# A change to a kernel

A Trainium2 kernel in raw Bass. Each change is traced through the code before it is run; then its result is given, and at the end why.

## The inputs

From the reference program:

~~~python
D_MODEL = 1024
BATCH = 1
SEQ = 512
DEPTH = 1
CTX_LEN = 256
GRID_W = 64
EPS = 1e-6
HEAD_DIM = 64
ROPE_THETA = 10000.0
ATT_HEADS = 8
ATT_KV_HEADS = 2
ATT_GROUP = ATT_HEADS // ATT_KV_HEADS
WINDOW = 128
ATT_BLOCK = 128
ATT_Q_W = ATT_HEADS * HEAD_DIM
ATT_KV_W = ATT_KV_HEADS * HEAD_DIM
SSM_HEADS = 8
SSM_HEAD_DIM = 64
SSM_INNER = SSM_HEADS * SSM_HEAD_DIM
SSM_GROUPS = 2
SSM_STATE = 64
SSM_CONV = 3
SSM_CHUNK = 128
SSM_BC_W = SSM_GROUPS * SSM_STATE
SSM_XBC_W = SSM_INNER + 2 * SSM_BC_W
DT_MIN = 0.001
DT_MAX = 0.1
FNET_GROUPS = 8
FNET_GROUP_DIM = 64
FNET_WIDTH = FNET_GROUPS * FNET_GROUP_DIM
SCONV_WIDTH = 512
SCONV_K = 3
N_BRANCHES = 4
BRANCH_W = 512
IN_SIZES = (ATT_Q_W, ATT_KV_W, ATT_KV_W, SSM_INNER, SSM_XBC_W, 2 * SSM_HEADS, FNET_WIDTH, 3 * SCONV_WIDTH)
IN_PROJ_W = sum(IN_SIZES)
N_EXPERTS = 32
N_EXPERT_GROUPS = 8
EXPERTS_PER_GROUP = N_EXPERTS // N_EXPERT_GROUPS
TOP_K = 2
D_EXPERT = 512
EXPERT_BLOCK = 128
~~~

The reference program's inputs, by name, type and shape:

~~~text
x: float32 [1, 512, 1024]
c: float32 [1, 1024]
ctx: float32 [1, 256, 1024]
c_ctx: float32 [1024]
norm1_w: float32 [1, 1024]
norm2_w: float32 [1, 1024]
w_ada: float32 [1, 1024, 6144]
b_ada: float32 [1, 6144]
w_in: float32 [1, 1024, 4112]
attn_sink: float32 [1, 8]
ssm_conv_w: float32 [1, 3, 768]
ssm_conv_b: float32 [1, 768]
ssm_dt_bias: float32 [1, 2, 8]
ssm_a_log: float32 [1, 2, 8]
ssm_d: float32 [1, 8]
ssm_norm_w: float32 [1, 512]
sconv_w: float32 [1, 3, 512]
w_gate: float32 [1, 1024, 4096]
b_gate: float32 [1, 4096]
w_branch: float32 [1, 4, 512, 1024]
w_o: float32 [1, 1024, 1024]
w_router: float32 [1024, 32]
router_bias: float32 [32]
moe_w1: float32 [1, 32, 1024, 512]
moe_w3: float32 [1, 32, 1024, 512]
moe_w2: float32 [1, 32, 512, 1024]
final_norm_w: float32 [1024]
~~~

## The kernel

This version passes the check below. Parts that the changes do not touch are left out, as marked.

~~~python
from contextlib import ExitStack
import numpy as np
import concourse.bass as bass
from concourse import mybir
F32 = mybir.dt.float32
FR = mybir.dt.float32r
I32 = mybir.dt.int32
U32 = mybir.dt.uint32
ALU = mybir.AluOpType
ACT = mybir.ActivationFunctionType
AX = mybir.AxisListType
P = 128
D, KD = 1024, 8
S, NCH = 512, 4
# ... lines 15 to 18 left out
NE, NG, EPG = 32, 8, 4
BLK = 128
SLOTS = 3
MAXH = 2 * S // (BLK // 2 + 1)
MAXU = SLOTS * MAXH
UNIT = 4096
# ... lines 25 to 27 left out
HALF = BLK // 2
NTAB = 2 * (MAXU + 6)
UM = 3 * NTAB
UM_N = UM + 5
EARLY = 2
E0 = NE // 2
VD = P + 16
NCOS = S // 2 + 1
C_ID, C_LE, C_GE, C_LT, C_GT, C_ONE, C_PERM, C_BD, C_MASK = 0, 128, 256, 384, 512, 640, 768, 896, 1152
# ... lines 37 to 41 left out
R_DTB, R_ALOG, R_D, R_SINK, R_RB, R_IE, R_IG, R_IB, R_IH = 0, 16, 32, 40, 48, 80, 112, 120, 248
R_N = 376
MIX_ORDER = (3, 2, 0, 1)
def timeline():
# ... lines 46 to 92 left out
    for i, n in enumerate(MIX_ORDER):
        if i == 3:
            t += [x for x in ssm if x]
            ssm = []
        for d in range(8):
# ... lines 98 to 104 stand in the diff
    if k in ("xbc", "xbcc"):
        return "xbc", s[1]
    if k in ("k", "kc"):
        return (k[0],)
# ... lines 109 to 134 left out
def bank_plan(steps):
    used, plan, rot = {}, {}, 0
    for s in steps:
# ... lines 138 to 141 left out
        elif k in ("gate", "proj", "O"):
# ... lines 143 to 147 left out
        elif k == "h2tr":
            b = 3 + s[1] % 2 * 2
        elif k in ("V", "T"):
            b = 5
        elif k in ("xtr", "btr", "F", "ytr"):
            b = 3 + s[1] % 2 * 4
        elif k in ("G", "y") and s[1] >= 2:
# ... lines 155 to 157 left out
        elif k == "ssq2" or s == ("mod", 0):
# ... lines 159 to 163 left out
        elif k in ("ynorm", "macc", "zk", "rtk", "dt"):
            continue
        elif k == "mr":
            b = 4 + s[1]
        elif k == "z":
            b = 3 + s[1]
        elif k == "rt":
# ... lines 171 to 180 stand in the diff
        plan[s] = (b, used[b])
        if k == "S" and len(head(2 * s[1])[3]) > 4:
            used[2] = used.get(2, 0) + 1
            plan["S5", s[1]] = (2, used[2])
# ... lines 185 to 197 left out
class Tally:
    def __init__(self, eng):
        self.eng, self.count, self.last = eng, {}, None
    def __call__(self, sem, value=None):
        n = self.count.get(sem.name, 0) + 1 if value is None else value
        self.count[sem.name] = n
        self.last = (sem, n)
        return sem, 1
# ... lines 206 to 209 left out
def build(nc, xT, ctxT, adaw, stream, consts, cossin, dft, cols, rows, wv, wrt, umap, wa, wb, w2, h2d, ybuf, gfin, out):
    ctx = ExitStack()
    BASE = 16512
    def at(name, off, shape, dt=F32):
        return nc.alloc_sbuf_tensor_at(name, shape, dt, offset=BASE + off)
# ... lines 215 to 267 left out
    CT = at("CT", 193728, [P, C_N])
# ... lines 269 to 272 left out
    RW = at("RW", o, [P, R_N]); o += up(R_N * 4)
    gf_at = [o]
    rsx = at("rsx", o, [P, S]); macc = [at("macc0", o, [P, S]), at("macc1", 170176, [P, S])]; mtmp = at("mtmp", o, [P, S]); o += up(2048)
    mods = at("mods", o, [P, 48, 2]); o += up(384)
# ... lines 277 to 290 left out
    ering = at("ering", 0, [P, SLOTS, 3, UNIT])
    sqs = at("sqs", 98304, [P, 4, S])
    hA = at("hA", 131072, [P, KD, S])
    h2t = at("h2t", 114688, [P, NCH, D])
    m0 = SLOTS * 3 * UNIT * 4
    dg = at("dg", 106496, [P, D])
    Xr = at("Xr", 177344, [P, KD, NCH, P])
    G2 = at("G2", 193728 + C_MASK * 4, [P, S])
    gfr = [at("gfr0", gf_at[0], [P, S]), at("gfr1", gf_at[1], [P, S])]
    WR = at("WR", m0, [P, KD, NE]); m0 += 1024
    um = at("um", m0, [P, UM_N]); m0 += up(UM_N * 4)
    ru = at("ru", m0, [P, 2]); m0 += 32
    vrow = at("vrow", m0, [P, 2, NTAB]); m0 += up(2 * NTAB * 4)
    swk = at("swk", m0, [P, KD, NE]); g16 = at("g16", m0, [P, 4, NCH, 16]); m0 += 1024
    swv = at("swv", m0, [P, NE]); m0 += 128
    rst = at("rst", m0, [P, 2, NCH]); m0 += 32
    lg = at("lg", m0, [P, NCH, NE]); m0 += 512
    both = at("both", m0, [P, 2, NCH, NE]); sel = at("sel", m0, [P, NCH, NE]); m0 += 512
    selm = at("selm", m0, [P, NCH, NE]); m0 += 512
    oh = at("oh", m0, [P, 2, NCH, NE]); m0 += 1024
    asg = at("asg", m0, [P, NCH, NE]); m0 += 512
    w32 = at("w32", m0, [P, NCH, NE]); m0 += 512
    w32b = at("w32b", m0, [P, NCH, NE]); m0 += 512
    g8 = at("g8", m0, [P, 6, NCH, 8]); m0 += 768
    sml = at("sml", m0, [P, 16, NCH]); m0 += 256
    cnt = at("cnt", m0, [P, 4, NE]); m0 += 512
    ucat = at("ucat", m0, [P, 4, 2 * NE]); m0 += 1024
    slotf = at("slotf", m0, [P, 2, NCH]); m0 += 32
    wts = at("wts", m0, [P, 2, NCH]); m0 += 32
    bex = at("bex", m0, [P, 2 * NE]); m0 += 256
# ... lines 321 to 327 stand in the diff
    tabt = at("tabt", m0, [P, NTAB], U32); m0 += up(NTAB * 4)
# ... lines 329 to 335 stand in the diff
    at_ = [at(f"at_{h}", m0 + 1024 * h, [P, S // 2]) for h in range(2)]; m0 += 2048
    assert m0 <= 177344, m0
    gat = at("gat", 0, [P, 2, NCH, D])
    fin = at("fin", 32768, [P, NCH, D])
    sq3 = at("sq3", 49152, [P, D])
    orow = at("orow", 53248, [P, NCH, D])
    rs3 = at("rs3", 69632, [P, 3, NCH])
    psum = ctx.enter_context(nc.psum_tensor("psum", [P, 8, 512], F32))
    def bk(b, n=1):
        return psum[:, b:b + n, :].rearrange("p b n -> p (b n)")
    steps = timeline()
    plan = bank_plan(steps)
    full = [ctx.enter_context(nc.semaphore(f"bank_full{i}")) for i in range(8)]
    empty = [ctx.enter_context(nc.semaphore(f"bank_read{i}")) for i in range(8)]
    def sem(name):
        return ctx.enter_context(nc.semaphore(name))
    x_in, c_in, const_in, cs_in, dft_in, small_in = map(sem, "x_in c_in const_in cs_in dft_in small_in".split())
    tile_in = [sem(f"tile_in{i}") for i in range(RING)]
    ada_tile = [sem(f"ada_tile{i}") for i in range(2)]
    ada_in = [sem(f"ada_in{i}") for i in range(4)]
    hi_ready, lo_ready, hhi_ready, hlo_ready, zk_done, mhi_ready, mlo_ready = map(
        sem, "hi_ready lo_ready hhi_ready hlo_ready zk_done mhi_ready mlo_ready".split())
    wv_in, macc_ready, sum_ready = sem("wv_in"), sem("macc_ready"), sem("sum_ready")
    x_again, wr_in, um_in = sem("x_again"), sem("wr_in"), sem("um_in")
    dve_c, act_c, pool_c = sem("dve_chain"), sem("act_chain"), sem("pool_chain")
    sq_ready, silu_e, sil_ready = map(sem, "sq_ready silu_e sil_ready".split())
    hm_ready, h_ready, padz = map(sem, "hm_ready h_ready padz".split())
    conv_done, tanh_done, xbc_ready, rope_ready = map(sem, "conv_done tanh_done xbc_ready rope_ready".split())
    dt_abs, dt_exp, dta_ready, ea_ready, wdd_ready, cds_ready = map(sem, "dt_abs dt_exp dta_ready ea_ready wdd_ready cds_ready".split())
    z_tanh, fodd_ready = sem("z_tanh"), sem("fodd_ready")
    smax_ready, exp_done, prob_ready = sem("smax_ready"), sem("exp_done"), sem("prob_ready")
    xdd_ready, am_ready, xd_ready = map(sem, "xdd_ready am_ready xd_ready".split())
    m_ready, gm_ready, y_done, ysq_done, ystd, ynorm_done = map(sem, "m_ready gm_ready y_done ysq_done ystd ynorm_done".split())
    bhi_ready, blo_ready = sem("bhi_ready"), sem("blo_ready")
    gate_done, merge_done = sem("gate_done"), sem("merge_done")
    xt_full, xs_ready, h_full, sig_ready, a1_done, act_ready = [
# ... lines 372 to 378 stand in the diff
    fin_ready, xrow_full, xrow_ready, gf_in, dg_ready, std3, out_ready, out_done, lg_ready, slot_ready = map(
        sem, "fin_ready xrow_full xrow_ready gf_in dg_ready std3 out_ready out_done lg_ready slot_ready".split())
    sq2_ready, ha_ready, sum2_ready, half_ready = map(sem, "sq2_ready ha_ready sum2_ready half_ready".split())
    sq7_ready, swk_ready, rst_ready = map(sem, "sq7_ready swk_ready rst_ready".split())
    rexp, asg_ready, pa_ready, bex_ready, oneb_ready, route_done = map(
        sem, "rexp asg_ready pa_ready bex_ready oneb_ready route_done".split())
# ... lines 385 to 392 left out
    for i_, s_ in enumerate(steps):
        x_ = tile_of(s_)
# ... lines 395 to 426 left out
    def job_full(eng, s):
        b, n = plan[s]
        eng.wait_ge(full[b], n)
    def job_read(eng, s):
        b, n = plan[s]
        eng.wait_ge(empty[b], n)
    def claim(eng, s):
        b, n = plan[s]
        if n > 1:
            eng.wait_ge(empty[b], n - 1)
        return b
# ... lines 438 to 443 left out
    def _(sp):
        sp.dma_start(QC[:, :], cols).then_inc(small_in, 16)
        sp.dma_start(RW[:, :], rows).then_inc(small_in, 16)
# ... lines 447 to 481 left out
        def early(u, k):
            sp.dma_start(ering[:, u, k, :], weights[k][E0 + u]).then_inc(w_in[u][k], 16)
        def chosen(j, k, e):
            sp.dma_start(ering[:, j, k, :], weights[k][bass.ds(e, 1), :, :].rearrange("a p n -> (a p) n")
                         ).then_inc(w_in[j][k], 16)
# ... lines 487 to 494 left out
        for c in range(NCH):
            job_read(sp, ("h2tr", c))
            sp.dma_start(h2d[c * P:(c + 1) * P, :], h2t[:, c, :]).then_inc(h2_out, 16)
        job_full(sp, ("bexp",))
        sp.wait_ge(route_done, 1)
        job_full(sp, ("g2",))
# ... lines 501 to 508 stand in the diff
        with sp.Fori(0, ROUNDS) as i:
            for j in range(SLOTS):
                u = i * SLOTS + j + SLOTS
                with sp.If(u < n):
                    e = sp.value_load(brow[0:1, bass.ds(u, 1)], min_val=0, max_val=NE - 1)
                    for k in range(3):
                        if k < 2:
                            sp.wait_ge(w13_free, i * SLOTS + j + 1)
                        else:
                            sp.wait_ge(y_full[0], i * SLOTS + j + 1)
                        chosen(j, k, e)
        nh = sp.value_load(nbk[0:1, 0:1], min_val=0, max_val=MAXU)
        for h, last in enumerate((n, nh)):
            sp.wait_ge(y_out[h], last * 16 + 16)
            sp.sem_inc(rows_home, 1)
# ... lines 524 to 531 left out
    def _(pe):
        def mm(out, lhsT, rhs, start, stop):
            return nc.tensor.matmul(out, lhsT, rhs, start=start, stop=stop)
        ID = CT[:, C_ID:C_ID + P]
        def three(out, w_hi, w_lo, h_hi, h_lo, start, stop):
# ... lines 537 to 542 stand in the diff
                o = (4 * u + j) * 2
                ins = mm(bk(0)[:, o:o + 2], modrow[:, u, j * P:j * P + P], QC[:, Q_SUM:Q_SUM + 2], True, True)
            return ins
        def split_there(x):
            pe.wait_ge(hi_ready, split_index[x] + 1)
            pe.wait_ge(lo_ready, split_index[x] + 1)
        def project(s, cols, x, ctx_side):
            b = claim(pe, s)
# ... lines 551 to 555 left out
            return ins.then_inc(full[b], 1)
        for s in steps:
            k0 = s[0]
            if k0 in ("ssq", "ssqc"):
                if k0 == "ssq":
                    pe.wait_ge(const_in, 16)
                b = claim(pe, s)
                pe.wait_ge(sum_ready, 1 if k0 == "ssq" else 2)
                if k0 == "ssq":
                    ins = mm(bk(b), CT[:, C_ONE:C_ONE + P], sq[:, 0, :], True, True)
                else:
                    for i in range(2):
                        ins = mm(bk(b)[:, 0:SC], CT[:, C_ONE:C_ONE + P], sq[:, KD, i * SC:i * SC + SC], i == 0, i == 1)
                ins.then_inc(full[b], 1)
            elif k0 == "mod" and s[1]:
                b = claim(pe, s)
                pe.wait_ge(macc_ready, 4 * s[1])
                for j in range(4):
                    ins = mm(bk(b)[:, 2 * j:2 * j + 2], macc[s[1] % 2][:, j * P:j * P + P], CT[:, C_ONE:C_ONE + 2], True, True)
                ins.then_inc(full[b], 1)
            elif k0 == "mr":
                b = claim(pe, s)
# ... lines 578 to 587 left out
                ins.then_inc(full[b], 1)
            elif k0 == "mod":
                to_columns(3).then_inc(full[0], 1)
# ... lines 591 to 600 left out
            elif k0 in ("v", "vc"):
# ... lines 602 to 608 left out
                ins.then_inc(full[b], 1)
            elif k0 == "zk":
                split_there(s)
                hi, lo = hi_place(s), lo_place(s)
                for c in range(NCH):
# ... lines 614 to 618 left out
                    if s[1] == 3:
                        ins.then_inc(full[b], 1)
                if s[1] < 3:
                    ins.then_inc(zk_done, 1)
            elif k0 == "rot":
                b = claim(pe, s)
                job_read(pe, ("k",) if s[1] == 0 else ("q", s[1] - 1))
                mm(bk(b), CT[:, C_PERM:C_PERM + P], ropet[:, s[1] % 2, :], True, True).then_inc(full[b], 1)
            elif k0 == "dec":
# ... lines 628 to 634 left out
                ins.then_inc(full[b], 1)
            elif k0 == "xtr":
# ... lines 637 to 641 left out
                ins.then_inc(full[b], 1)
            elif k0 == "btr":
# ... lines 644 to 647 left out
                ins.then_inc(full[b], 1)
            elif k0 == "V":
# ... lines 650 to 657 left out
                ins.then_inc(full[b], 1)
            elif k0 == "F":
# ... lines 660 to 667 left out
                ins.then_inc(full[b], 1)
            elif k0 == "st":
# ... lines 670 to 678 left out
                ins.then_inc(full[b], 1)
            elif k0 == "G":
# ... lines 681 to 683 left out
                mm(bk(b)[:, 0:P], xbcT[g * 64:g * 64 + 64, 4, o:o + P], xbcT[g * 64:g * 64 + 64, 5, o:o + P],
                   True, True).then_inc(full[b], 1)
            elif k0 == "seg":
# ... lines 687 to 690 left out
                mm(bk(b), CT[:, m:m + P], Am[:, d, :], True, True).then_inc(full[b], 1)
            elif k0 == "yoff":
# ... lines 693 to 699 left out
                ins.then_inc(full[b], 1)
            elif k0 == "y":
# ... lines 702 to 709 left out
                ins.then_inc(full[b], 1)
            elif k0 == "ytr":
# ... lines 712 to 716 left out
                ins.then_inc(full[b], 1)
            elif k0 == "S":
# ... lines 719 to 724 left out
                for i, c in enumerate(keys):
# ... lines 726 to 733 left out
                    if i == 3:
                        ins.then_inc(full[plan[s][0]], 1)
                    if i == 4:
                        ins.then_inc(full[plan["S5", p][0]], 1)
            elif k0 == "T":
# ... lines 739 to 745 left out
                ins.then_inc(full[b], 1)
            elif k0 == "O":
# ... lines 748 to 757 left out
                ins.then_inc(full[b], 1)
# ... lines 759 to 761 left out
            elif k0 == "proj":
# ... lines 763 to 782 left out
                ins.then_inc(full[b], 1)
            elif k0 == "wo":
# ... lines 785 to 794 left out
                ins.then_inc(full[b], 1)
            elif k0 == "ssq2":
# ... lines 797 to 799 left out
                for c in range(NCH):
                    for q in (0, KD - 1):
                        ins = mm(bk(b)[:, 2 * c:2 * c + 2], sqs[:, sq_tile(q), c * P:c * P + P], CT[:, C_ONE:C_ONE + 2], q == 0, q > 0)
                ins.then_inc(full[b], 1)
            elif k0 == "sw":
                b = claim(pe, s)
                pe.wait_ge(swk_ready, 1)
                for k in range(KD):
                    ins = mm(bk(b)[:, 0:NE], CT[:, C_ONE:C_ONE + P], swk[:, k, :], k == 0, k == KD - 1)
                ins.then_inc(full[b], 1)
            elif k0 == "rtk":
                k = s[1]
                b = claim(pe, ("rt",)) if k == 0 else plan[("rt",)][0]
# ... lines 813 to 816 left out
                for c in range(NCH):
                    ins = mm(bk(4 + c)[:, 0:NE], hA[:, k, c * P:c * P + P], WR[:, k, :], k == 0, k == KD - 1)
                if k == KD - 1:
                    ins.then_inc(full[b], 1)
            elif k0 == "h2tr":
                b = claim(pe, s)
                c = s[1]
                if c == 0:
                    job_read(pe, ("rt",))
                for k in range(KD):
                    ins = nc.tensor.transpose(bk(b, 2)[:, k * P:k * P + P], hA[:, k, c * P:c * P + P], ID)
                ins.then_inc(full[b], 1)
            elif k0 == "g2":
                b = claim(pe, s)
                pe.wait_ge(dg_ready, 1)
                for q in range(2):
                    ins = mm(bk(b)[q * HALF:q * HALF + HALF, :], CT[:, C_ONE:C_ONE + HALF], dg[:, q * S:q * S + S], True, True)
                ins.then_inc(full[b], 1)
            elif k0 == "cnt":
                b = claim(pe, s)
                pe.wait_ge(asg_ready, 1)
                ones = CT[:, C_ONE:C_ONE + P]
                rank = bk(b)[:, NE:NE + NCH * NE]
                mm(rank, CT[:, C_LT:C_LT + P], asg[:, :, :].rearrange("p c n -> p (c n)"), True, False)
# ... lines 841 to 846 stand in the diff
                mm(bk(b)[0:1, 0:P], bec[:, 0:1], ID, True, True).then_inc(full[b], 1)
            elif k0 == "tab":
                b = claim(pe, s)
                for i in range(8):
# ... lines 851 to 905 stand in the diff
                        with pe.If(i < nh):
                            up_and_gate(1, j, i + 1, here)
# ... lines 908 to 915 stand in the diff
                    down(0, j, u + 1, here)
        for c in range(NCH):
            b = 2 + c % 2 * 2
            if c >= 2:
                pe.wait_ge(xrow_ready, c - 1)
            for k in range(KD):
                ins = nc.tensor.transpose(bk(b, 2)[:, k * P:k * P + P], H[:, k, c * P:c * P + P], ID)
            ins.then_inc(xrow_full, 1)
    @block.scalar
    def _(act):
# ... lines 926 to 930 left out
        A(ea[:, :], RW[:, R_ALOG:R_ALOG + 16], ACT.Exp).then_inc(*t(ea_ready))
# ... lines 932 to 944 left out
        for s in steps:
# ... lines 946 to 949 left out
            if k0 in ("ssq", "ssqc"):
# ... lines 951 to 953 left out
                A(out[:, :], bk(b)[:, 0:n], ACT.Sqrt, scale=1.0 / D, bias=QC[:, Q_EPS:Q_EPS + 1]).then_inc(*t(empty[b], plan[s][1]))
# ... lines 955 to 958 left out
            elif s == ("mod", 0):
                for w, dst in enumerate((Hx, hcx)):
                    for k in range(KD):
                        act.wait_ge(hm_ready, w * KD + k + 1)
                        A(dst[:, k, :], dst[:, k, :], ACT.Identity, bias=mods[:, k, w:w + 1]).then_inc(*t(h_ready))
# ... lines 964 to 1121 left out
            elif k0 == "ssq2":
                b, _n = plan[s]
                job_full(act, s)
                A(rst[:, 0, :], bk(b)[:, 0:8].rearrange("p (c t) -> p c t", t=2)[:, :, 0], ACT.Sqrt, scale=1.0 / D,
                  bias=QC[:, Q_EPS:Q_EPS + 1]).then_inc(*t(empty[b], plan[s][1]))
            elif k0 == "h2tr":
# ... lines 1128 to 1130 left out
                A(h2t[:, s[1], :], bk(b, 2), ACT.Copy, scale=rst[:, 1, s[1]:s[1] + 1]).then_inc(*t(empty[b], plan[s][1]))
            elif k0 == "g2":
                b, _n = plan[s]
                job_full(act, s)
                A(G2[:, :], bk(b), ACT.Copy).then_inc(*t(empty[b], plan[s][1]))
            elif k0 == "rt":
# ... lines 1137 to 1139 left out
            elif k0 == "tab":
                act.wait_ge(oneb_ready, 1)
                for i in range(8):
                    A(oneb[:, i, :], oneb[:, i, :], ACT.Copy, scale=QC[:, Q_DST + i:Q_DST + i + 1]).then_inc(*t(tab_ready))
        HB, AT, YB = [bk(2), bk(3)], [bk(4), bk(5)], [bk(6), bk(7)]
        def sigma(h, count):
            act.wait_ge(h_full[h], count)
            A(sg[h][:, :], HB[h][:, 0:S // 2], ACT.Sigmoid).then_inc(sig_ready[h], 1)
        def act_columns(h, count):
            act.wait_ge(at_full[h], count)
            A(at_[h][:, :], AT[h][:, 0:S // 2], ACT.Copy).then_inc(at_ready[h], 1)
        sigma(0, 1)
# ... lines 1152 to 1163 stand in the diff
                with act.If(u + 1 < n):
                    sigma(0, u + 2)
        for c in range(NCH):
            act.wait_ge(xrow_full, c + 1)
            A(Xr[:, :, c, :], bk(2 + c % 2 * 2, 2).rearrange("p (k n) -> p k n", k=KD), ACT.Copy).then_inc(xrow_ready, 1)
        A(sqw[:, :], QC[:, Q_EPS:Q_EPS + 1], ACT.Sqrt).then_inc(*t(act_c))
        for c in range(NCH):
# ... lines 1171 to 1174 left out
            A(rs3[:, 1, c:c + 1], rs3[:, 0, c:c + 1], ACT.Sqrt, scale=1.0 / D, bias=QC[:, Q_EPS:Q_EPS + 1]).then_inc(*t(std3))
    @block.vector
    def _(v):
        t = Tally(v)
        V_ = nc.vector
        def link(ins):
            ins.then_inc(*t(dve_c))
            t.settle()
        def TT(out, a, b, op):
            return V_.tensor_tensor(out, a, b, op)
# ... lines 1185 to 1206 left out
                                    ALU.mult).then_inc(*t(xbc_ready))
        def norm_probs(h):
            W = len(head(h)[3]) * P
            v.wait_ge(exp_done, 2 * h + 2)
# ... lines 1211 to 1216 stand in the diff
            v.wait_ge(sq_ready, first + 1)
            for k in range(first + 1, last):
                v.wait_ge(sq_ready, k + 1)
                ins = TT(sq[:, first, :], sq[:, first, :], sq[:, k, :], ALU.add)
# ... lines 1221 to 1224 left out
        for s in steps:
# ... lines 1226 to 1230 left out
            if k0 in ("ssq", "ssqc", "ssq2"):
                job_read(v, s)
                if k0 == "ssq2":
# ... lines 1234 to 1240 left out
            elif k0 == "sw":
                v.wait_ge(wr_in, 16)
                link(V_.memset(pa[:, 0, :], 0.0))
                link(V_.memset(pa[:, 0, E0:E0 + EARLY], -float(HALF) / P))
                link(V_.memset(ucat[:, 3, :], 0.0))
                link(V_.memset(ucat[:, 3, NE:NE + 1], float(EARLY)))
                TT(dg[:, :].rearrange("p (k n) -> p k n", k=KD), CT[:, C_ID:C_ID + P].unsqueeze(1).to_broadcast([P, KD, P]),
                   hb(mods[:, 40:48, 0], P), ALU.mult).then_inc(*t(dg_ready))
                TT(swk[:, :, :], WR[:, :, :], hb(mods[:, 24:32, 0], NE), ALU.mult).then_inc(*t(swk_ready))
                job_full(v, s)
                V_.tensor_copy(swv[:, :], bk(b)[:, 0:NE]).then_inc(*t(empty[b], plan[s][1]))
            elif s == ("mod", 0):
                job_full(v, s)
                TT(mods[:, 0:16, :], bk(b)[:, 0:32].rearrange("p (j w) -> p j w", w=2),
# ... lines 1255 to 1426 left out
            elif k0 == "seg":
# ... lines 1428 to 1431 left out
                TT(e3, e3, Gm[:, d, :].unsqueeze(1).to_broadcast([P, 4, P]), ALU.mult).then_inc(*t(m_ready))
            elif k0 == "yoff":
# ... lines 1434 to 1437 left out
                TT(y4, bk(b).rearrange("p (d h n) -> p d h n", d=2, h=4),
                   e4.unsqueeze(3).to_broadcast([P, 2, 4, HD]), ALU.mult).then_inc(*t(empty[b], plan[s][1]))
# ... lines 1440 to 1501 left out
            elif k0 == "rt":
# ... lines 1503 to 1511 left out
                link(TT(sel[:, :, :], lg[:, :, :], RW[:, R_RB:R_RB + NE].unsqueeze(1).to_broadcast([P, NCH, NE]), ALU.add))
# ... lines 1513 to 1522 left out
                def first_max(out, x, iota, tmp, sm):
                    n = x.shape[2]
                    link(V_.tensor_reduce(sm, x, AX.X, ALU.max))
                    link(TT(tmp, x, sm.unsqueeze(2).to_broadcast([P, NCH, n]), ALU.is_equal))
                    link(V_.scalar_tensor_tensor(tmp, tmp, -1000.0, iota.unsqueeze(1).to_broadcast([P, NCH, n]),
                                                 ALU.mult, ALU.add))
                    link(V_.tensor_reduce(sm, tmp, AX.X, ALU.min))
                    link(TT(out, tmp, sm.unsqueeze(2).to_broadcast([P, NCH, n]), ALU.is_equal))
                first_max(g8[:, 3], g8[:, 0], RW[:, R_IG:R_IG + 8], g8[:, 1], sml[:, 0])
# ... lines 1532 to 1534 left out
                def flat(x):
                    return x.rearrange("p c g -> p (c g)").unsqueeze(2).to_broadcast([P, NCH * 8, 4])
                link(TT(m4, s4, flat(g8[:, 3]), ALU.mult))
                link(TT(m4, m4, flat(g8[:, 4]), ALU.add))
                first_max(oh[:, 0], selm[:, :, :], RW[:, R_IE:R_IE + NE], w32[:, :, :], sml[:, 1])
                link(V_.scalar_tensor_tensor(selm[:, :, :], oh[:, 0], -1.0e31, selm[:, :, :], ALU.mult, ALU.add))
                first_max(oh[:, 1], selm[:, :, :], RW[:, R_IE:R_IE + NE], w32[:, :, :], sml[:, 1])
                TT(asg[:, :, :], oh[:, 0], oh[:, 1], ALU.add).then_inc(*t(asg_ready))
                t.settle()
                for c in range(NCH):
                    t.settle()
# ... lines 1546 to 1551 stand in the diff
                link(V_.tensor_scalar(hv, C[:, 0, :], float(HALF), None, ALU.is_gt))
                for q in range(1, S // BLK):
                    link(V_.scalar_tensor_tensor(hv, C[:, 0, :], float(q * BLK + HALF), hv, ALU.is_gt, ALU.add))
                link(V_.tensor_scalar(C[:, 1, :], hv, float(BLK), None, ALU.mult))
                link(TT(lt, C[:, 0, :], C[:, 1, :], ALU.is_gt))
# ... lines 1557 to 1562 left out
                link(V_.tensor_scalar(bex[:, :], ucat[:, 1, :], ru[:, 0:1], None, ALU.is_le))
                V_.tensor_reduce(bec[:, 0:1], bex[:, :], AX.X, ALU.add).then_inc(*t(bex_ready))
                link(TT(ucat[:, 2, :], ucat[:, 1, :], ucat[:, 0, :], ALU.subtract))
                hs, ls = ucat[:, 2, 0:NE], ucat[:, 2, NE:2 * NE]
                link(TT(C[:, 2, :], ls, hs, ALU.subtract))
# ... lines 1568 to 1578 stand in the diff
                link(TT(w32b[:, :, cols_], w32b[:, :, cols_], sdt[:, :, :], ALU.subtract))
                V_.scalar_tensor_tensor(w32b[:, :, :], w32b[:, :, :], float(BLK), rk, ALU.mult, ALU.add).then_inc(*t(empty[b], plan[s][1]))
                job_read(v, s)
                job_full(v, ("bexp",))
                link(V_.tensor_copy(brow[0:1, :], bk(plan[("bexp",)][0])[0:1, 0:P]))
# ... lines 1584 to 1586 left out
                link(V_.tensor_scalar(sde[0:1, 2:3], nh_[0:1, :], 1.0, float(SLOTS), ALU.max, ALU.mult))
                TT(nbk[0:1, 1:2], sde[0:1, 2:3], n_, ALU.max).then_inc(*t(route_done))
                def over_experts(x):
                    link(TT(both[:, :, :, :], oh[:, :, :, :], x.unsqueeze(1).to_broadcast([P, 2, NCH, NE]), ALU.mult))
                    return both[:, :, :, :].rearrange("p k c n -> p (k c) n")
                link(V_.tensor_reduce(slotf[:, :, :].rearrange("p k c -> p (k c)"), over_experts(w32b[:, :, :]), AX.X, ALU.add))
                sf = slotf[:, :, :].rearrange("p k c -> p (k c)")
                link(V_.tensor_copy(bpi[:, 0], sf))
                link(V_.tensor_scalar(bpi[:, 1], bpi[:, 0], HALF.bit_length() - 1, None, ALU.arith_shift_right))
                link(V_.tensor_copy(bpf[:, 1], bpi[:, 1]))
# ... lines 1597 to 1602 stand in the diff
                link(TT(vrow[:, 0], vrow[:, 0], vrow[:, 1], ALU.subtract))
                TT(oneb[:, :, :], vrow[:, 0].unsqueeze(1).to_broadcast([P, 8, NTAB]),
                   hb(bpf[:, 1], NTAB), ALU.is_equal).then_inc(*t(oneb_ready))
                link(V_.tensor_reduce(wts[:, :, :].rearrange("p k c -> p (k c)"), over_experts(lg[:, :, :]), AX.X, ALU.add))
                link(TT(sml[:, 2], wts[:, 0, :], wts[:, 1, :], ALU.add))
                link(V_.reciprocal(sml[:, 2], sml[:, 2]))
# ... lines 1609 to 1654 stand in the diff
        def rows_sum(c):
            v.wait_ge(gat_in[c], 16)
            v.wait_ge(xrow_ready, c + 1)
            f = fin[:, c, :].rearrange("p (k n) -> p k n", k=KD)
# ... lines 1659 to 1662 left out
        def rows_norm(c):
# ... lines 1664 to 1667 left out
            for q in range(2):
                o = slice(q * S, q * S + S)
# ... lines 1670 to 1677 left out
    def _(g_):
        t = Tally(g_)
        G_ = nc.gpsimd
        def hb(ap, n):
            return ap.unsqueeze(2).to_broadcast([P, ap.shape[1], n])
        seg_i = 0
        for s in steps:
            k0 = s[0]
            t.settle()
            if k0 == "st":
                d, k = s[1:]
                c = st_chunk[d][k]
                if s == ("st", 0, 0):
                    g_.wait_ge(wdd_ready, 1)
                    job_read(g_, ("z", 3))
# ... lines 1693 to 1698 left out
            elif k0 == "seg":
                c, g, d = s[1:]
                if (c, g) == (0, 0):
                    job_full(g_, ("F", 3))
                    g_.wait_ge(rope_ready, 5)
# ... lines 1704 to 1709 left out
                if g == 0:
                    if c:
                        job_full(g_, ("y", c - 1, 1))
# ... lines 1713 to 1715 left out
        g_.wait_ge(merge_done, 32)
        for h in range(2):
            G_.memset(xr[h][:, :], 0.0).then_inc(*t(xr_zero))
# ... lines 1719 to 1721 left out
        def gather_at(h, at_rows):
            g_.sem_inc(idx_used, 1)
            G_.indirect_dma_start(out=xr[h][:, :], out_offset=None, in_=token_half,
                                  in_offset=bass.IndirectOffsetOnAxis(ap=at_rows, axis=0),
                                  bounds_check=2 * S - 1, oob_is_err=False).then_inc(xr_in[h], 16)
        def gather(h, col, count):
            G_.tensor_copy(idx[:, h:h + 1], tabt[:, col]).then_inc(idx_ready[h], 1)
            g_.wait_ge(idx_ready[h], count - 1)
            gather_at(h, idx[:, h:h + 1])
        def scatter(h, rows_):
            g_.sem_inc(idx_used, 1)
            G_.indirect_dma_start(out=row_half, in_=rows_[:, :], in_offset=None,
                                  out_offset=bass.IndirectOffsetOnAxis(ap=idx[:, 2 + h:3 + h], axis=0),
                                  bounds_check=4 * S - 1, oob_is_err=False).then_inc(y_out[h], 16)
        def rows_home_at(h, col, count):
            g_.wait_ge(y_read[h], count)
            G_.tensor_copy(idx[:, 2 + h:3 + h], tabd[:, col]).then_inc(idx_ready[2 + h], 1)
            g_.wait_ge(idx_ready[2 + h], count)
            scatter(h, ysb[h])
        for h in range(2):
            G_.tensor_copy(idx[:, 2 + h:3 + h], QC[:, Q_DUMP:Q_DUMP + 1]).then_inc(idx_ready[2 + h], 1)
            g_.wait_ge(idx_ready[2 + h], 1)
            scatter(h, xr[h])
        for h in range(2):
            g_.wait_ge(y_out[h], 16)
# ... lines 1747 to 1774 stand in the diff
    ctx.close()
def constants():
    p, f = np.arange(P)[:, None], np.arange(P)[None, :]
    perm = np.zeros((P, P))
# ... lines 1779 to 1803 left out
def kernel(**inputs):
# ... lines 1805 to 1813 left out
    w_in = a["w_in"][0]
# ... lines 1815 to 1838 left out
        elif kind in ("bg", "cg", "sx"):
# ... lines 1840 to 1861 left out
        _np.zeros((P, 1), _np.float32), _np.arange(P, dtype=_np.float32)[:, None],
# ... lines 1863 to 1868 left out
        _np.arange(BLK, dtype=_np.float32), (_np.arange(BLK) % HALF).astype(_np.float32)])
# ... lines 1870 to 1873 left out
    ins = {"xT": xT, "ctxT": ctxT, "adaw": ada[:4], "stream": stream, "consts": consts, "cossin": cossin, "dft": dft, "cols": cols,
           "rows": rows, "wv": _np.concatenate([chan(v, KD), chan(dt, KD)], axis=2), "wrt": chan(a["w_router"], KD), "umap": umap, "wa": w13[:, 0], "wb": w13[:, 1], "w2": w2,
           "gfin": _np.broadcast_to(a["final_norm_w"][None, :], (P, D))}
    ins = {"in_" + k: _np.ascontiguousarray(v) for k, v in ins.items()}
# ... lines 1878 to 1886 left out
~~~

## The check

Each version is built for the chip and then run in the instruction-level simulator with its race detector on. The run must end, and the outputs must be finite and agree with the reference within bounds. A version can fail by a data race, a semaphore race, a deadlock, NaN or inf, wrong values, a read of memory that it has not written, or a refusal by the build. The simulator fills memory that was never written with NaN and refuses most reads of bytes that still belong to an earlier tile.

## Change 1, to the kernel above

~~~diff
--- before.py
+++ after.py
@@ -98,7 +98,8 @@
             t += [("gate", n, d)] + side() + side() + [("proj", n, d)] + side() + side()
     for d in range(8):
         t += [("wo", d)] + ([("sw",)] if d == 1 else []) + ([("rtk", d - 2)] if d > 1 else [])
-    t += [("rtk", 6), ("ssq2",), ("rtk", 7), ("rt",)] + [("h2tr", c) for c in range(NCH)] + [("g2",), ("cnt",), ("bexp",), ("tab",)]
+    t += [("rtk", 6), ("ssq2",), ("rtk", 7), ("rt",)] + [("h2tr", c) for c in range(NCH)] + [("g2",), ("cnt",), ("pick", 0), ("bexp",), ("pick", 1),
+                                                                   ("up0",), ("tab",)]
     return t
 def tile_of(s):
     k = s[0]
@@ -171,10 +172,12 @@
             b = 7
         elif k == "g2":
             b = 3
-        elif k == "cnt":
-            b = 2
-        elif k == "tab":
-            b = 2
+        elif k == "pick":
+            b = s[1]
+        elif k == "bexp":
+            b = 5
+        elif k == "up0":
+            continue
         else:
             b = 7
         used[b] = used.get(b, 0) + 1
@@ -321,7 +324,8 @@
     bec = at("bec", m0, [P, 2]); m0 += 32
     brow = at("brow", m0, [1, P], I32); m0 += 512
     nbk = at("nbk", m0, [1, 2], I32); m0 += 32
-    sde = at("sde", m0, [P, 4]); sdt = at("sdt", m0 + 32, [P, NCH, EARLY]); m0 += 64
+    sde = at("sde", m0, [P, 4]); sv = at("sv", m0 + 64, [P, NCH, EARLY]); m0 += 32
+    sdt = at("sdt", m0 + 32, [P, NCH, EARLY]); m0 += 64
     bpf = at("bpf", m0, [P, 4, 8]); m0 += 128
     bpi = at("bpi", m0, [P, 2, 8], I32); m0 += 64
     tabd = at("tabd", m0, [P, NTAB], U32); m0 += up(NTAB * 4)
@@ -329,7 +333,8 @@
     idx = at("idx", m0, [P, 4], U32); m0 += 32
     xr = [at(f"xr{h}", m0 + 2048 * h, [P, S]) for h in range(2)]; m0 += 4096
     pa = at("pa", m0, [P, NCH + 1, NE])
-    onep = at("onep", m0 + 2048, [P, 8, BLK]); oneb = at("oneb", m0 + 6144, [P, 8, NTAB])
+    ohs = at("ohs", 131072, [P, NCH, EARLY * HALF])
+    onep = at("onep", 131072 + 2048, [P, 8, BLK]); oneb = at("oneb", 131072 + 6144, [P, 8, NTAB])
     xs_ = [at(f"xs_{h}", m0 + 2048 * h, [P, S]) for h in range(2)]; m0 += 4096
     ysb = [at(f"ysb{h}", m0 + 2048 * h, [P, S]) for h in range(2)]; m0 += 4096
     sg = [at(f"sg{h}", m0 + 1024 * h, [P, S // 2]) for h in range(2)]; m0 += 2048
@@ -372,7 +377,7 @@
         [sem(f"{name}{h}") for h in range(2)] for name in "xt_full xs_ready h_full sig_ready a1_done act_ready".split()]
     at_full, at_ready, y_full, y_read, y_out, xr_in = [
         [sem(f"{name}{h}") for h in range(2)] for name in "at_full at_ready y_full y_read y_out xr_in".split()]
-    w13_free, xr_zero, idx_used, gathers_out, rows_home = map(sem, "w13_free xr_zero idx_used gathers_out rows_home".split())
+    w13_free, xr_zero, idx_used, ohs_ready, rows_home = map(sem, "w13_free xr_zero idx_used ohs_ready rows_home".split())
     idx_ready = [sem(f"idx_ready{q}") for q in range(4)]
     w_in = [[sem(f"w_in{j}_{k}") for k in range(3)] for j in range(SLOTS)]
     gat_in, h2_out, tab_ready = [sem(f"gat_in{c}") for c in range(NCH)], sem("h2_out"), sem("tab_ready")
@@ -501,8 +506,9 @@
         e = sp.value_load(brow[0:1, EARLY:EARLY + 1], min_val=0, max_val=NE - 1)
         chosen(EARLY, 0, e)
         sp.wait_ge(h2_out, 16 * NCH)
-        sp.wait_ge(gathers_out, 1)
+        job_full(sp, ("pick", 1))
         chosen(EARLY, 1, e)
+        job_full(sp, ("tab",))
         chosen(EARLY, 2, e)
         sp.wait_ge(route_done, 3)
         n = sp.value_load(nbk[0:1, 1:2], min_val=1, max_val=MAXU)
@@ -537,6 +543,41 @@
             mm(out, w_hi, h_hi, start, False)
             mm(out, w_hi, h_lo, False, False)
             return mm(out, w_lo, h_hi, False, stop)
+        XT, HB, AT, YB = [bk(0), bk(1)], [bk(2), bk(3)], [bk(4), bk(5)], [bk(6), bk(7)]
+        def tokens_in(h, count):
+            pe.wait_ge(xr_in[h], 16 * count)
+            for q in range(4):
+                ins = nc.tensor.transpose(XT[h][:, q * P:q * P + P], xr[h][:, q * P:q * P + P], ID)
+            ins.then_inc(xt_full[h], 1)
+        def up_and_gate(h, j, count, arrived_at, frees=False):
+            pe.wait_ge(xs_ready[h], count)
+            for k in range(KD):
+                if k % 4 == 0:
+                    pe.wait_ge(w_in[j][k // 4], arrived_at)
+                o = k % 4 * P + k // 4 * HALF
+                for c in range(2):
+                    w = (k % 4 * 2 + c) * S
+                    ins = mm(HB[h][c * HALF:c * HALF + HALF, :], xs_[h][:, o:o + HALF], ering[:, j, k // 4, w:w + S],
+                             k == 0, k == KD - 1)
+                    if frees and k + c == 0:
+                        ins.then_inc(w13_free, 1)
+            ins.then_inc(h_full[h], 1)
+        def act_turn(h, count):
+            pe.wait_ge(act_ready[h], count)
+            for q in range(2):
+                ins = nc.tensor.transpose(AT[h][:, q * P:q * P + P], sg[h][:, q * P:q * P + P], ID)
+            ins.then_inc(at_full[h], 1)
+        def down(h, j, count, arrived_at):
+            pe.wait_ge(at_ready[h], count)
+            pe.wait_ge(y_read[h], count)
+            pe.wait_ge(w_in[j][2], arrived_at)
+            for f in range(4):
+                o = f % 2 * P + f // 2 * HALF
+                for c in range(2):
+                    w = f * D + c * S
+                    ins = mm(YB[h][c * HALF:c * HALF + HALF, :], at_[h][:, o:o + HALF], ering[:, j, 2, w:w + S],
+                             f == 0, f == 3)
+            ins.then_inc(y_full[h], 1)
         def to_columns(u):
             job_read(pe, ("mr", u))
             for j in range(4):
@@ -841,6 +882,18 @@
                 pe.wait_ge(pa_ready, 1)
                 mm(rank, ones, pa[:, 0:NCH, :].rearrange("p c n -> p (c n)"), False, True)
                 mm(bk(b)[:, 0:NE], ones, pa[:, NCH, :], True, True).then_inc(full[b], 1)
+            elif k0 == "pick":
+                b = claim(pe, s)
+                pe.wait_ge(ohs_ready, 1)
+                for k in range(4):
+                    o = (s[1] * 4 + k) * P
+                    for c in range(NCH):
+                        if k == 0:
+                            job_read(pe, ("h2tr", c))
+                        ins = mm(bk(b)[:, k * P:k * P + P], h2t[:, c, o:o + P], ohs[:, c, :], c == 0, c == NCH - 1)
+                ins.then_inc(full[b], 1)
+            elif k0 == "up0":
+                up_and_gate(0, 0, 1, 16)
             elif k0 == "bexp":
                 b = claim(pe, s)
                 pe.wait_ge(bex_ready, 1)
@@ -851,55 +904,20 @@
                     pe.wait_ge(tab_ready, i + 1)
                     ins = mm(bk(b)[:, 0:NTAB], onep[:, i, :], oneb[:, i, :], i == 0, i == 7)
                 ins.then_inc(full[b], 1)
-        XT, HB, AT, YB = [bk(0), bk(1)], [bk(2), bk(3)], [bk(4), bk(5)], [bk(6), bk(7)]
-        def tokens_in(h, count):
-            pe.wait_ge(xr_in[h], 16 * count)
-            for q in range(4):
-                ins = nc.tensor.transpose(XT[h][:, q * P:q * P + P], xr[h][:, q * P:q * P + P], ID)
-            ins.then_inc(xt_full[h], 1)
-        def up_and_gate(h, j, count, arrived_at):
-            pe.wait_ge(xs_ready[h], count)
-            for k in range(KD):
-                if k % 4 == 0:
-                    pe.wait_ge(w_in[j][k // 4], arrived_at)
-                o = k % 4 * P + k // 4 * HALF
-                for c in range(2):
-                    w = (k % 4 * 2 + c) * S
-                    ins = mm(HB[h][c * HALF:c * HALF + HALF, :], xs_[h][:, o:o + HALF], ering[:, j, k // 4, w:w + S],
-                             k == 0, k == KD - 1)
-            ins.then_inc(h_full[h], 1)
-        def act_turn(h, count):
-            pe.wait_ge(act_ready[h], count)
-            for q in range(2):
-                ins = nc.tensor.transpose(AT[h][:, q * P:q * P + P], sg[h][:, q * P:q * P + P], ID)
-            ins.then_inc(at_full[h], 1)
-        def down(h, j, count, arrived_at):
-            pe.wait_ge(at_ready[h], count)
-            pe.wait_ge(y_read[h], count)
-            pe.wait_ge(w_in[j][2], arrived_at)
-            for f in range(4):
-                o = f % 2 * P + f // 2 * HALF
-                for c in range(2):
-                    w = f * D + c * S
-                    ins = mm(YB[h][c * HALF:c * HALF + HALF, :], at_[h][:, o:o + HALF], ering[:, j, 2, w:w + S],
-                             f == 0, f == 3)
-                    if h == 0 and f + c == 0:
-                        ins.then_inc(w13_free, 1)
-            ins.then_inc(y_full[h], 1)
         job_read(pe, ("g2",))
-        for c in range(NCH):
-            job_read(pe, ("h2tr", c))
+        job_read(pe, ("tab",))
         pe.wait_ge(route_done, 3)
-        tokens_in(0, 1)
-        up_and_gate(0, 0, 1, 16)
-        tokens_in(1, 1)
-        tokens_in(0, 2)
         nh = pe.value_load(nbk[0:1, 0:1], min_val=0, max_val=MAXU)
         n = pe.value_load(nbk[0:1, 1:2], min_val=1, max_val=MAXU)
+        act_turn(0, 1)
+        up_and_gate(0, 1, 2, 16, True)
+        tokens_in(0, 1)
+        tokens_in(1, 1)
+        down(0, 0, 1, 16)
         with pe.Fori(0, ROUNDS) as i:
-            for j in range(SLOTS):
-                u = i * SLOTS + j
-                here, then = i * 16 + 16, i * 16 + 16 + 16 * (j == SLOTS - 1)
+            for q in range(SLOTS):
+                u, j = i * SLOTS + q + 1, (q + 1) % SLOTS
+                here, then = i * 16 + 16 * (1 + (q == 2)), i * 16 + 16 * (1 + (q > 0))
                 with pe.If(u < n):
                     act_turn(0, u + 1)
                     if j == SLOTS - 1:
@@ -908,8 +926,8 @@
                             tokens_in(1, i + 2)
                             act_turn(1, i + 1)
                     with pe.If(u + 1 < n):
-                        up_and_gate(0, (j + 1) % SLOTS, u + 2, then)
-                        tokens_in(0, u + 3)
+                        up_and_gate(0, (j + 1) % SLOTS, u + 2, then, True)
+                        tokens_in(0, u + 1)
                     if j == SLOTS - 1:
                         with pe.If(i < nh):
                             down(1, j, i + 1, here)
@@ -1152,12 +1170,14 @@
         act.wait_ge(route_done, 3)
         nh = act.value_load(nbk[0:1, 0:1], min_val=0, max_val=MAXU)
         n = act.value_load(nbk[0:1, 1:2], min_val=1, max_val=MAXU)
+        act_columns(0, 1)
+        sigma(0, 2)
         with act.Fori(0, ROUNDS) as i:
-            for j in range(SLOTS):
-                u = i * SLOTS + j
+            for q in range(SLOTS):
+                u = i * SLOTS + q + 1
                 with act.If(u < n):
                     act_columns(0, u + 1)
-                    if j == SLOTS - 1:
+                    if q == 1:
                         with act.If(i < nh):
                             sigma(1, i + 1)
                             act_columns(1, i + 1)
@@ -1211,6 +1231,26 @@
             link(TT(amx[:, h, 4:5], amx[:, h, 2:3], amx[:, h, 3:4], ALU.add))
             link(V_.reciprocal(amx[:, h, 5:6], amx[:, h, 4:5]))
             V_.tensor_scalar(sc[:, h % 3, 0:W], sc[:, h % 3, 0:W], amx[:, h, 5:6], None, ALU.mult).then_inc(*t(prob_ready))
+        XT, HB, YB = [bk(0), bk(1)], [bk(2), bk(3)], [bk(6), bk(7)]
+        def token_columns(h, count):
+            v.wait_ge(xt_full[h], count)
+            TT(xs_[h][:, :].rearrange("p (q a n) -> p q a n", q=4, a=2), XT[h].rearrange("p (q a n) -> p q a n", q=4, a=2),
+               mods[:, 24:32, 0].rearrange("p (a q) -> p q a", q=4).unsqueeze(3).to_broadcast([P, 4, 2, HALF]),
+               ALU.add).then_inc(xs_ready[h], 1)
+        def first_tokens(s_):
+            TT(xs_[0][:, :].rearrange("p (q a n) -> p q a n", q=4, a=2),
+               bk(0, 2).rearrange("p (a q m) -> p q a m", a=2, q=4)[:, :, :, s_ * HALF:s_ * HALF + HALF],
+               mods[:, 24:32, 0].rearrange("p (a q) -> p q a", q=4).unsqueeze(3).to_broadcast([P, 4, 2, HALF]),
+               ALU.add).then_inc(xs_ready[0], 1)
+        def silu_times(h, count):
+            v.wait_ge(sig_ready[h], count)
+            TT(sg[h][:, :], sg[h][:, :], HB[h][:, 0:S // 2], ALU.mult).then_inc(a1_done[h], 1)
+            v.wait_ge(a1_done[h], count)
+            TT(sg[h][:, :], sg[h][:, :], HB[h][:, S // 2:S], ALU.mult).then_inc(act_ready[h], 1)
+        def rows_out(h, count, full_at):
+            v.wait_ge(y_full[h], full_at)
+            v.wait_ge(y_out[h], 16 * count)
+            TT(ysb[h][:, :], YB[h], G2[:, :], ALU.mult).then_inc(y_read[h], 1)
         def hb(ap, n):
             return ap.unsqueeze(2).to_broadcast([P, ap.shape[1], n])
         for first, last in ((0, KD), (KD, KD + NCH)):
@@ -1546,6 +1586,12 @@
                     TT(pa[:, c + 1, :], pa[:, c, :], asg[:, c, :], ALU.add).then_inc(*t(dve_c if c < NCH - 1 else pa_ready))
             elif k0 == "cnt":
                 job_full(v, s)
+                rk = bk(b)[:, NE:NE + NCH * NE].rearrange("p (c n) -> p c n", n=NE)
+                cols_ = slice(E0, E0 + EARLY)
+                link(V_.scalar_tensor_tensor(sv[:, :, :], rk[:, :, cols_], float(HALF + 1), asg[:, :, cols_], ALU.add, ALU.mult))
+                TT(ohs[:, :, :].rearrange("p c (s n) -> p c s n", s=EARLY),
+                   RW[:, R_IB + 1:R_IB + 1 + HALF].unsqueeze(1).unsqueeze(1).to_broadcast([P, NCH, EARLY, HALF]),
+                   sv[:, :, :].unsqueeze(3).to_broadcast([P, NCH, EARLY, HALF]), ALU.is_equal).then_inc(*t(ohs_ready))
                 C = cnt
                 link(V_.tensor_copy(C[:, 0, :], bk(b)[:, 0:NE]))
                 hv, lt = ucat[:, 0, 0:NE], ucat[:, 0, NE:2 * NE]
@@ -1568,11 +1614,9 @@
                 link(TT(C[:, 2, :], C[:, 2, :], hv, ALU.subtract))
                 def each(x):
                     return x.unsqueeze(1).to_broadcast([P, NCH, NE])
-                rk = bk(b)[:, NE:NE + NCH * NE].rearrange("p (c n) -> p c n", n=NE)
                 link(TT(w32b[:, :, :], rk, each(C[:, 1, :]), ALU.is_ge))
                 link(TT(w32b[:, :, :], w32b[:, :, :], each(C[:, 2, :]), ALU.mult))
                 link(TT(w32b[:, :, :], w32b[:, :, :], each(hs), ALU.add))
-                cols_ = slice(E0, E0 + EARLY)
                 link(V_.scalar_tensor_tensor(sde[:, 0:EARLY], hs[:, cols_], nh_, um[:, UM + 3:UM + 5], ALU.subtract, ALU.subtract))
                 link(V_.scalar_tensor_tensor(sdt[:, :, :], rk[:, :, cols_], 0.0, sde[:, 0:EARLY].unsqueeze(1).to_broadcast([P, NCH, EARLY]),
                                              ALU.is_lt, ALU.mult))
@@ -1597,6 +1641,9 @@
                 link(V_.scalar_tensor_tensor(bpf[:, 0], bpf[:, 1], -float(HALF), sf, ALU.mult, ALU.add))
                 link(TT(onep[:, :, :], RW[:, R_IH:R_IH + BLK].unsqueeze(1).to_broadcast([P, 8, BLK]), hb(bpf[:, 0], BLK),
                         ALU.is_equal))
+                for q in range(2):
+                    job_full(v, ("pick", q))
+                first_tokens(0)
                 link(V_.tensor_scalar(ru[:, 1:2], nh_, 2.0, None, ALU.mult))
                 link(V_.scalar_tensor_tensor(vrow[:, 0], um[:, 0:NTAB], ru[:, 1:2], RW[:, R_IB:R_IB + NTAB], ALU.add, ALU.max))
                 link(V_.scalar_tensor_tensor(vrow[:, 1], um[:, NTAB:2 * NTAB], nh_, um[:, 2 * NTAB:UM], ALU.is_le, ALU.mult))
@@ -1609,46 +1656,34 @@
                 for k in range(2):
                     link(TT(wts[:, k, :], wts[:, k, :], sml[:, 2], ALU.mult))
             elif k0 == "tab":
+                silu_times(0, 1)
+                v.wait_ge(h_full[0], 1)
+                first_tokens(1)
                 job_full(v, s)
                 link(V_.tensor_scalar(tabd[:, :], bk(b)[:, 0:NTAB], QC[:, Q_DUMP:Q_DUMP + 1], None, ALU.add))
                 V_.tensor_scalar(tabt[:, :], tabd[:, :], 4 * S + 2 * S - 1, None, ALU.bitwise_and).then_inc(*t(slot_ready))
-        XT, HB, YB = [bk(0), bk(1)], [bk(2), bk(3)], [bk(6), bk(7)]
-        def token_columns(h, count):
-            v.wait_ge(xt_full[h], count)
-            TT(xs_[h][:, :].rearrange("p (q a n) -> p q a n", q=4, a=2), XT[h].rearrange("p (q a n) -> p q a n", q=4, a=2),
-               mods[:, 24:32, 0].rearrange("p (a q) -> p q a", q=4).unsqueeze(3).to_broadcast([P, 4, 2, HALF]),
-               ALU.add).then_inc(xs_ready[h], 1)
-        def silu_times(h, count):
-            v.wait_ge(sig_ready[h], count)
-            TT(sg[h][:, :], sg[h][:, :], HB[h][:, 0:S // 2], ALU.mult).then_inc(a1_done[h], 1)
-            v.wait_ge(a1_done[h], count)
-            TT(sg[h][:, :], sg[h][:, :], HB[h][:, S // 2:S], ALU.mult).then_inc(act_ready[h], 1)
-        def rows_out(h, count, full_at):
-            v.wait_ge(y_full[h], full_at)
-            v.wait_ge(y_out[h], 16 * count)
-            TT(ysb[h][:, :], YB[h], G2[:, :], ALU.mult).then_inc(y_read[h], 1)
         for h in range(2):
             v.sem_inc(y_read[h], 1)
         job_read(v, ("g2",))
-        token_columns(0, 1)
-        silu_times(0, 1)
-        token_columns(1, 1)
-        token_columns(0, 2)
         v.wait_ge(route_done, 3)
         nh = v.value_load(nbk[0:1, 0:1], min_val=0, max_val=MAXU)
         n = v.value_load(nbk[0:1, 1:2], min_val=1, max_val=MAXU)
+        silu_times(0, 2)
+        token_columns(0, 1)
+        token_columns(1, 1)
+        rows_out(0, 1, 1)
         with v.Fori(0, ROUNDS) as i:
-            for j in range(SLOTS):
-                u = i * SLOTS + j
-                if j == SLOTS - 1:
+            for q in range(SLOTS):
+                u = i * SLOTS + q + 1
+                if q == 1:
                     with v.If(i < nh):
                         silu_times(1, i + 1)
                         token_columns(1, i + 2)
                 with v.If(u < n):
                     with v.If(u + 1 < n):
                         silu_times(0, u + 2)
-                        token_columns(0, u + 3)
-                    if j == SLOTS - 1:
+                        token_columns(0, u + 1)
+                    if q == 1:
                         with v.If(i < nh):
                             rows_out(1, i + 1, i + 1)
                     rows_out(0, u + 1, u + 1)
@@ -1747,28 +1782,26 @@
         g_.wait_ge(slot_ready, 1)
         g_.wait_ge(h2_out, 16 * NCH)
         for h in range(2):
-            gather_at(h, tabt[:, h * (2 * SLOTS - 1):h * (2 * SLOTS - 1) + 1])
-        g_.sem_inc(gathers_out, 1)
+            gather_at(h, tabt[:, 2 * EARLY + h:2 * EARLY + h + 1])
         for h in range(2):
             g_.wait_ge(xt_full[h], 1)
-            gather(h, (slice(2, 3), slice(4 * SLOTS - 1, 4 * SLOTS))[h], 2)
-        g_.wait_ge(xt_full[0], 2)
-        gather(0, slice(4, 5), 3)
+            gather(h, (slice(2 * SLOTS, 2 * SLOTS + 1), slice(4 * SLOTS - 1, 4 * SLOTS))[h], 2)
         g_.wait_ge(route_done, 3)
         nh = g_.value_load(nbk[0:1, 0:1], min_val=0, max_val=MAXU)
         n = g_.value_load(nbk[0:1, 1:2], min_val=1, max_val=MAXU)
+        rows_home_at(0, slice(0, 1), 2)
         with g_.Fori(0, ROUNDS) as i:
-            for j in range(SLOTS):
-                u = i * SLOTS + j
+            for q in range(SLOTS):
+                u = i * SLOTS + q + 1
                 with g_.If(u < n):
-                    if j == SLOTS - 1:
+                    if q == 1:
                         with g_.If(i < nh):
                             g_.wait_ge(xt_full[1], i + 2)
                             gather(1, bass.ds(i * (2 * SLOTS) + 6 * SLOTS - 1, 1), i + 3)
                     with g_.If(u + 1 < n):
-                        g_.wait_ge(xt_full[0], u + 3)
-                        gather(0, bass.ds(u * 2 + 6, 1), u + 4)
-                    if j == SLOTS - 1:
+                        g_.wait_ge(xt_full[0], u + 1)
+                        gather(0, bass.ds(u * 2 + 6, 1), u + 2)
+                    if q == 1:
                         with g_.If(i < nh):
                             rows_home_at(1, bass.ds(i * (2 * SLOTS) + 2 * SLOTS - 1, 1), i + 2)
                     rows_home_at(0, bass.ds(u * 2, 1), u + 2)
~~~

### Trace

1. The diff, hunk by hunk.
   - timeline: the steps ("pick",0), ("pick",1) and ("up0",) are added around ("bexp",) and ("tab",).
   - bank_plan: pick goes to banks 0 and 1, bexp to 5, up0 has no bank, and cnt and tab move from 2 to the default 7.
   - SBUF: new `sv`. `ohs`, `onep` and `oneb` are placed at 131072.
   - Semaphores: `gathers_out` goes, `ohs_ready` comes.
   - SP: the waits before `chosen(EARLY, 1..2)` change.
   - PE: the helpers move up, pick and up0 are added, `w13_free` moves to up_and_gate, and a wait on tab is added. The unit loop starts at unit 1.
   - ACT, DVE, Pool: the same shift by one unit. DVE gains sv/ohs and `first_tokens`, with its silu pulled into the tab step.

2. Space. SLOTS*3*UNIT*4 = 147456, MAXH = 1024//65 = 15, MAXU = 45, NTAB = 102. With `up` rounding to 32 (its definition is left out), the printed items run as follows:
   - WR to 148480, um to 149728, ru to 149760, vrow to 150592, swk to 151616, swv and rst to 151776;
   - lg, sel, selm to 153312, oh to 154336, asg, w32, w32b to 155872, g8 to 156640, sml to 156896, cnt to 157408, ucat to 158432;
   - slotf, wts, bex to 158752, bec, brow, nbk to 159328.

   sde/sdt now take 96 bytes, to 159424. Then bpf, bpi, tabd, tabt and idx reach 160512, xr 164608, xs 168704, ysb 172800, sg 174848 and at_ 176896. The limit is 177344, so it fits.

3. Does `sv` share bytes with `sdt`? sv is at old m0+64. m0 then grows by 32, and sdt is at m0+32, which is also old m0+64. They are the same 32 bytes. sv is written and then read by the ohs TT, both before the linked chain that ends in the write of sdt. All of these are on VectorE, and links wait on completion in between. sv is never read again. The overlap is harmless.

4. `ohs` 131072..133120, `onep` to 137216, `oneb` (3264 bytes) to 140480. This is hA's range and also ering slot 2, k=2.
   - hA's late readers are the h2tr transposes. DVE writes ohs after `job_full(v, s)` of cnt, which follows them on PE. The Trainium skill's TensorE page says matmuls complete in program order, and a transpose is a matmul. That is ordered.
   - The DMA `chosen(EARLY, 2, e)` now waits `job_full(sp, ("tab",))`, after PE's last read of onep, oneb and ohs. That closes.
   - h2t (114688..131072) is slot 2, k=1. `job_full(sp, ("pick", 1))` follows both picks, and `h2_out` covers the stores. That closes.

5. xs_[0] over pa. pa is at m0, 640 bytes, inside xs_[0]. PE reads pa in cnt, and DVE passes cnt's full before `first_tokens(0)` writes. onep and oneb no longer lie over xs_, ysb or sg, so sigma may write sg early. No clash.

6. The pick matmuls: lhsT `h2t[:, c, o:o+P]` is 128 tokens by 128 channels, and rhs `ohs[:, c, :]` is 128 columns. Each k accumulates over four chunks into its own 128 columns. A `start` on k+1 clears bits over the bank, but the earlier k has finished by then, so its data remain. `job_read(pe, ("h2tr", c))` at k == 0 runs for all four chunks, covering the ACT writes of h2t. `claim` guards banks 0 and 1.

7. Bank 2 in up0 has no claim. PE waits `xs_ready[0]` 1, which DVE raises after all its earlier work, and the picks waited for ACT's last h2tr. Earlier readers of bank 2 on either engine are therefore finished. Weights `w_in[0][0..1]` at 16 come from the early loads.

8. Order of the early steps: PE runs cnt, pick 0, bexp, pick 1, up0, tab.
   - DVE, inside its cnt branch, raises ohs_ready and bex_ready, waits bexp, waits both picks, raises xs_ready to 1, then oneb_ready.
   - ACT scales oneb (tab_ready 1..8) and then runs sigma(0,1) on h_full 1.
   - DVE in tab runs silu_times(0,1), waits h_full[0] 1 and runs first_tokens(1), so xs_ready becomes 2. It then waits tab's full.

   PE's up0 needs only xs_ready 1, and PE's tab needs tab_ready and `claim`. No cycle so far.

9. Bank 7 counts. Let rt's number there be r; rt is printed with bank 7. After rt, cnt gets r+1 and tab gets r+2, since bexp has left for bank 5. The cnt claim needs empty[7] ≥ r, which `job_read(pe, ("rt",))` before h2tr already demands. DVE's `V_.scalar_tensor_tensor(w32b...).then_inc(*t(empty[b], plan[s][1]))` takes empty[7] to r+1. The tab claim needs r+1 and passes. bexp on bank 5 claims after h2tr 3, whose ACT read increments empty[5].

10. Next on PE after the steps: `job_read(pe, ("g2",))`, which ACT's G2 copy satisfies, then the new `job_read(pe, ("tab",))`. By `eng.wait_ge(empty[b], n)` this waits empty[7] ≥ r+2. Who gives the increment for tab? Its reader is DVE: `link(V_.tensor_scalar(tabd[:, :], bk(b)[:, 0:NTAB], ...))`. `link` does `ins.then_inc(*t(dve_c))`, so it raises `dve_chain`. The next instruction, on tabt, raises slot_ready. Neither touches empty[7].

11. Could another place raise it? ACT's tab branch raises only tab_ready, and sigma and act_columns raise sig_ready and at_ready. The printed DVE code after tab uses y_read, xs_ready, a1_done and act_ready. Pool cannot read PSUM and its printed tail does not name empty. SP only waits.

   Could an earlier surplus on empty[7] cover it? Every printed increment of a bank pairs one with plan's number, and Tally records that number as the value reached. A surplus would contradict its own counts. Left-out lines belong to earlier jobs, to other branches or to the code after the unit loop, and the tab branch is whole in the diff. The old code never waited on tab's empty, so the missing increment did no harm there.

12. Follow the stop. PE stays at empty[7] ≥ r+2 and never issues `act_turn(0, 1)`. at_full[0] stays 0, so ACT stays in `act_columns(0, 1)`. sigma(0, 2) is behind it, so DVE stays in `silu_times(0, 2)`. Pool issues its first gathers and then waits `xt_full[0]` 1, which only PE's tokens_in gives. SP waits for w13_free or y_out. Nothing outside can move PE.

13. Remaining places.
   - first_tokens(1) writes xs_[0] after h_full[0] 1, so up0's reads are done.
   - tokens_in(0,1) overwrites bank 0 only after up_and_gate has waited xs_ready 2, so both first_tokens have read it.
   - Gather counts: idx_ready[h] is raised to 1 by the first `gather(h, …, 2)`, which waits count-1 = 1.
   - Loop trip i=0: q=0 gives u=1, j=1; q=1 gives u=2, j=2; q=2 gives u=3, j=0 with `here` 32, the second fill of slot 0. These agree with SP's fills.

14. Weighing. The overlays and bank moves hold. The wait on tab's bank being read has no matching increment on any printed line. It is met on every schedule, before the unit loop, and nothing earlier in the trace fails. The forecast is a hang with PE held at `job_read(pe, ("tab",))`.

Verdict before the run: it deadlocks (chance of passing: 6 in 100).

### Result

The version deadlocked.

~~~text
DeadlockException: Deadlock detected!
simulate(): machine quiescent with 12 timeline(s) still parked — deadlock:
  The program has branches, so an instruction said to be still to come may never run.
  Core 0: PE is stuck at I-4523 (EventSemaphore, just before kernel.py:910): bank_read7 (Sem115) is 58 and must be >= 59. Everything found on this core that adds to it has run; DVE I-8226 (TensorScalarPtr, kernel.py:1624) is the last in program order.
  Core 0: DVE is stuck at I-8307 (TensorTensor, kernel.py:1204): sig_ready0 (Sem189) is 1 and must be >= 2. ACT I-6076 (Activation, kernel.py:946) would add 1, but comes 1 instruction after I-6074, where ACT is stuck; 3 more instructions would add to it.
  Core 0: PL is stuck at I-8603 (TensorCopy, kernel.py:1763): xt_full0 (Sem183) is 0 and must be >= 1. PE I-4568 (Matmult, kernel.py:550) would add 1, but comes 2
~~~

## Trying a fix

Steps 10 and 12 found this. PE's line has `bank_read7` at 58 and needing 59, the wait `job_read(pe, ("tab",))`; DVE's line waits for `sig_ready0` 2. The PL line is cut. The `tabd` read must raise `empty[b]` to the number in `plan`, replacing its `dve_chain` count.

~~~diff
--- before.py
+++ after.py
@@ -1661,5 +1661,6 @@
                 first_tokens(1)
                 job_full(v, s)
-                link(V_.tensor_scalar(tabd[:, :], bk(b)[:, 0:NTAB], QC[:, Q_DUMP:Q_DUMP + 1], None, ALU.add))
+                V_.tensor_scalar(tabd[:, :], bk(b)[:, 0:NTAB], QC[:, Q_DUMP:Q_DUMP + 1], None, ALU.add).then_inc(*t(empty[b], plan[s][1]))
+                job_read(v, s)
                 V_.tensor_scalar(tabt[:, :], tabd[:, :], 4 * S + 2 * S - 1, None, ALU.bitwise_and).then_inc(*t(slot_ready))
         for h in range(2):
~~~

The read of bank 7 now takes `bank_read7` from 58 to 59, which frees PE. `job_read(v, s)` keeps the write of `tabd` ahead of its use for `tabt`, as the link did. No SBUF or instruction order changes. The risk is a fault in the shifted unit loop that the hang hid; its printed counts, gather columns and slot fills agree when recounted, so a pass is likely. Chance of passing: 84 in 100.

The patched version passed the check.

The run confirms that the count was the only thing missing for the check; it does not test the two added lines apart, and the patched version was not run on a chip. The patch cures the fault, adds no order beyond the change's own wait, and gives up nothing of the change. By the code, that wait could instead go: `down(1, ...)` waits for `y_read[1]`, first raised after the `tabd` read. No run tested that.

## Why change 1 failed

A wait on a bank's read count needs an increment of that very semaphore, attached to the instruction that reads that job or to one ordered after the read; a chain count or a ready semaphore does not stand in for it. The rule comes from the code and the message. Before the change nobody waited on tab's read. A chip would be harmed too (not run): the Trainium skill's hang page names unsatisfiable semaphore waits as a cause of hangs.

The trace in hindsight. The trace's forecast was right. Steps 9 to 11 decided it, with r being 57.

Step 2 is false in "Then bpf, bpi, tabd, tabt and idx reach 160512": from 159424 the sum 128 + 64 + 416 + 416 + 32 gives 160480. The later totals are 32 too high as well, and at_ ends at 176864, still under 177344. That step guessed the rounding of `up`, whose definition is left out.

Step 11 rested partly on left-out lines; the message settles it by finding no further increment. Step 12's account of PE, DVE and Pool is confirmed. Its account of SP is not, as the message is cut off. The weighing of the overlays, bank moves and shifted loop in steps 13 and 14 is borne out by the patched version, which passed.

To carry over. When a change adds a wait on a bank's read count for a job that nobody waited on before, find the instruction that reads that job's bank and check that it, or something ordered after it, raises that very semaphore to the job's number, and not only a chain or a ready semaphore.
